# Transformer layer: two Strassen-style feed-forwards around gated attention branches

A Trainium2 kernel in Tile, and a series of changes to it. Each change is traced through the code, then its result is given.

The kernel runs a feed-forward block, a mixing stage with memory attention and eight attention units, and a second feed-forward block, on 512 rows of width 1024. Most matrix operands are split into a high and a low F32R part, and `mm3` accumulates three products in a PSUM bank taken by tag from `pp`. `ffn` forms seven products per item from sums of weight quadrants in `prep` and sums of activation quadrants in `combine`, and `run_jobs` prepares blocks ahead in a ring of six. The mixing stage interleaves attention steps, projections and gate products by the `PLAN_` strings, with the TensorE order there and inside each job of `run_jobs` fixed by `tc.manual_schedule`. Everything else is ordered by tile dependencies and by the slots of each tag.

## The inputs

The reference program's inputs, by name, type and shape:

~~~text
x: float32 [1, 512, 1024]
mem: float32 [1, 256, 1024]
ffn1_norm: float32 [1, 1024]
ffn1_wg: float32 [1, 1024, 2816]
ffn1_wu: float32 [1, 1024, 2816]
ffn1_wd: float32 [1, 2816, 1024]
mix_norm: float32 [1, 1024]
w_in: float32 [1, 1024, 3584]
a_q_norm: float32 [1, 64]
a_k_norm: float32 [1, 64]
a_lambda: float32 [1, 4, 64]
a_sub_norm: float32 [1, 128]
b_q_norm: float32 [1, 64]
b_k_norm: float32 [1, 64]
b_rel_bias: float32 [1, 8, 257]
mem_norm: float32 [1, 1024]
w_mem_kv: float32 [1, 1024, 1024]
c_q_norm: float32 [1, 128]
c_k_norm: float32 [1, 128]
w_gate: float32 [1, 1024, 3072]
b_gate: float32 [1, 3072]
w_branch: float32 [1, 3, 512, 1024]
w_out: float32 [1, 1024, 1024]
ffn2_norm: float32 [1, 1024]
ffn2_wg: float32 [1, 1024, 2816]
ffn2_wu: float32 [1, 1024, 2816]
ffn2_wd: float32 [1, 2816, 1024]
final_norm: float32 [1, 1024]
~~~

## The kernel

This version passes the check below. Parts that the changes do not touch are left out, as marked.

~~~python
import math
from contextlib import ExitStack
import numpy as np
import concourse.bass as bass
import concourse.tile as tile
from concourse import mybir
from concourse.masks import make_identity
from concourse._compat import with_exitstack
F32 = mybir.dt.float32
F32R = mybir.dt.float32r
AF = mybir.ActivationFunctionType
ALU = mybir.AluOpType
AX = mybir.AxisListType
PSUM = bass.MemoryType.PSUM
P = 128
D = 1024
S = 512
NT = S // P
ND = D // P
DFF = 2816
NF = DFF // P
NM = 256
NMT = NM // P
EPS = 1e-6
NEG = -1e30
AHEAD = 600
PLAN_C0 = "p4 c.qt p5 mk f6 c.sc f2 c.sc2 f2 c.qt f1 c.pt f1 c.pv"
PLAN_C = "c.sc f1 p2 u.ot c.ot p2 u.pt c.sc2 p2 u.qt p3 c.qt f1 u.sc f1 c.pt f1 u.pv f1 c.pv"
PLAN_A = "c.sc p2 c.ot c.sc2 p3 u.pt p2 u.qt u.ot p2 c.pt f2 u.sc f1 u.pv c.pv f3"
PLAN_B = "p5 u.pt p2 u.qt u.ot p2 f1 u.sc f1 u.pv f4"
PLAN_END = "p2 u.ot p1 u.pt p1 u.qt f1 u.sc f1 u.pv"
WARM = 32
CHUNKS = (4, 6, 6, 6)
HS = S // 2
LAMBDA_INIT = 0.8 - 0.6 * math.exp(-0.3 * 0)
C_SCALE = 128 ** -0.5
@with_exitstack
def layer_kernel(ctx: ExitStack, tc: tile.TileContext, a: dict, out: bass.AP):
    nc = tc.nc
    base = ctx.enter_context(tc.tile_pool(name="base", bufs=1))
    pp = ctx.enter_context(tc.tile_pool(name="pp", bufs=1, space=PSUM, reuse_waits="tile"))
    BANKS = {"s": 2, "g": 2, "p": 1, "o": 1, "t": 2}
    def f32(ap):
        return ap.bitcast(F32)
    def bank(tag):
        return pp.tile([P, 512], F32, tag=tag, name="ps_" + tag, bufs=BANKS[tag])
    turn = [0]
    def pair():
        tags = (("s", "s"), ("g", "g"), ("p", "o"))[turn[0] % 3]
        turn[0] += 1
        return [bank(t) for t in tags]
    def buf4k(name):
        return base.tile([P, 1024], F32, tag="raw", name=name, bufs=6)
    def split(raw, hi, lo, engine=None):
        nc.scalar.copy(out=hi, in_=raw)
        (engine or nc.vector).tensor_tensor(out=lo, in0=raw, in1=f32(hi), op=ALU.subtract)
    norm_pool = [None]
    def scratch(name):
        if isinstance(norm_pool[0], list):
            parts = norm_pool[0]
            parts.append(parts.pop(0))
            return parts[-1]
        pool, tag, bufs = norm_pool[0]
        return pool.tile([P, 1024], F32, tag=tag, name=name, bufs=bufs)
    def load(src, n):
        raw = buf4k("wraw")[:, :n]
        dst = raw
        if len(src.shape) == 3:
            dst = raw.rearrange("p (a b) -> p a b", a=src.shape[1])
        nc.sync.dma_start(out=dst, in_=src)
        return raw
    def weight(src, n, pool=None, tags=("whi", "wlo"), bufs=4, raw=None, engine=None):
        if raw is None:
            raw = load(src, n)
        hi, lo = ((pool or base).tile([P, 1024], F32R, tag=t, name=t, bufs=bufs)[:, :n] for t in tags)
        split(raw, hi, lo, engine)
        return hi, lo
    def mm3(ps, st, mv, first, last):
        nc.tensor.matmul(ps, lhsT=st[0], rhs=mv[0], start=first, stop=False)
        nc.tensor.matmul(ps, lhsT=st[0], rhs=mv[1], start=False, stop=False)
        return nc.tensor.matmul(ps, lhsT=st[1], rhs=mv[0], start=False, stop=last)
    def tiny(name, n=8, bufs=4):
        return base.tile([P, 8], F32, tag="y_" + name, name=name, bufs=bufs)[:, :n]
    def rsqrt(ms, who=""):
        n = ms.shape[-1]
        rs = tiny("rs" + who, n)
        nc.gpsimd.tensor_tensor(out=rs, in0=ms, in1=mhalf[:, :n], op=ALU.pow)
        return rs
    def rsqrt_mean(ss, n, inv, who):
        ms = tiny("ms" + who, n)
        nc.vector.tensor_scalar(out=ms, in0=ss, scalar1=inv, scalar2=EPS, op0=ALU.mult, op1=ALU.add)
        return rsqrt(ms, who)
    def load_gain(name):
        g = scratch("gain")
        nc.sync.dma_start(out=g, in_=a[name].partition_broadcast(P))
        return g[:, :512], g[:, 512:]
    def square_half(src, dump, ss):
        nc.scalar.activation(out=dump, in_=src, func=AF.Square, scale=1.0 / 32.0, accum_out=ss)
    def norm_half(xn, src, rs, gain, dh):
        d = slice(dh * 512, dh * 512 + 512)
        nc.vector.scalar_tensor_tensor(out=xn[:, d], in0=src[:, d], scalar=rs, in1=gain[dh],
                                       op0=ALU.mult, op1=ALU.mult)
    def transpose_half(xn, hh, hl, t, dh):
        ps = bank("t")
        for k in range(4):
            c = (dh * 4 + k) * P
            nc.tensor.transpose(ps[:, k * P:(k + 1) * P], xn[:, c:c + P], ident)
        cols = slice(t * P, (t + 1) * P)
        split(ps.rearrange("p (k t) -> p k t", k=4), hh[:, dh * 4:dh * 4 + 4, cols], hl[:, dh * 4:dh * 4 + 4, cols])
    def norm_T(src, ss, gain, h, t):
        ms = tiny("ms", 1)
        nc.vector.tensor_scalar(out=ms, in0=ss[:, 0:1], scalar1=EPS, scalar2=ss[:, 1:2], op0=ALU.add, op1=ALU.add)
        rs = rsqrt(ms)
        xn = scratch("xn")
        for dh in range(2):
            norm_half(xn, src, rs, gain, dh)
            transpose_half(xn, h[0], h[1], t, dh)
    def right_pool(name):
        return tc.tile_pool(name=name, bufs=1, side="right", reuse_waits="tile")
    def new_M(pool):
        mh, ml = (pool.tile([P, 7, 4, HS], F32R, name=n) for n in ("mhi", "mlo"))
        return {i: (mh[:, i - 1], ml[:, i - 1]) for i in range(1, 8)}
    quarters = [0]
    def quarter():
        quarters[0] += 1
        return base.tile([P, 1024], F32, tag=("w4", "kx")[quarters[0] % 2], name="quarter", bufs=2)
    def k4(ap):
        return ap.rearrange("p (k t) -> p k t", k=4)
    class Operands:
        def __init__(self, M, raw):
            self.M, self.raw = M, raw
        def rows(self, src, ss, gain, t):
            ms = tiny("ms", 1)
            nc.vector.tensor_scalar(out=ms, in0=ss[:, 0:1], scalar1=EPS, scalar2=ss[:, 1:2], op0=ALU.add, op1=ALU.add)
            rs = rsqrt(ms)
            xn = scratch("xn")
            for dh in range(2):
                norm_half(xn, src, rs, gain, dh)
                ps = bank("t")
                for k in range(4):
                    c = (dh * 4 + k) * P
                    nc.tensor.transpose(ps[:, k * P:(k + 1) * P], xn[:, c:c + P], ident)
                nc.scalar.copy(out=self.raw[dh][:, :, t * P:(t + 1) * P], in_=k4(ps))
            self.combine(t)
        def combine(self, t):
            M, (r0, r1) = self.M, self.raw
            sub = nc.vector.tensor_tensor
            cols, first = slice(t * P, (t + 1) * P), slice(t % 2 * P, (t % 2 + 1) * P)
            def part(i, raw, c):
                split(raw, M[i][0][:, :, c], M[i][1][:, :, c])
            if t < 2:
                part(1, r0[:, :, cols], cols)
                part(2, r1[:, :, cols], cols)
                return
            if t == 2:
                self.t1, self.t2 = k4(quarter()), k4(quarter())
            t1, t2 = self.t1, self.t2
            sub(out=t1[:, :, first], in0=r0[:, :, cols], in1=r0[:, :, first], op=ALU.subtract)
            sub(out=t2[:, :, first], in0=r1[:, :, cols], in1=t1[:, :, first], op=ALU.subtract)
            part(6, t2[:, :, first], first)
            if t == 3:
                lo, hi = slice(0, HS), slice(HS, S)
                split(t1, *M[5])
                t3, t4 = k4(quarter()), k4(quarter())
                sub(out=t3, in0=r1[:, :, hi], in1=r0[:, :, hi], op=ALU.subtract)
                split(t3, *M[7])
                sub(out=t4, in0=r1[:, :, lo], in1=t2, op=ALU.subtract)
                split(t4, *M[4])
                split(r1[:, :, hi], *M[3])
    def squares(src):
        ss = tiny("ss", 2)
        dump = scratch("sq")
        for dh in range(2):
            d = slice(dh * 512, dh * 512 + 512)
            square_half(src[:, d], dump[:, d], ss[:, dh:dh + 1])
        return ss
    Mp = right_pool("M1")
    M1 = new_M(Mp.__enter__())
    memp = tc.tile_pool(name="memp", bufs=1, reuse_waits="tile")
    norm_pool[0] = (memp.__enter__(), "norm", 3)
    x_dram = nc.dram_tensor("x_mid", (S, D), F32, kind="Internal").ap()
    x_sb = base.tile([P, NT, D], F32, tag="xy", name="x_sb")
    x_v = a["x"].rearrange("(t p) d -> p t d", p=P)
    w1_raw = []
    for t in range(NT):
        nc.sync.dma_start(out=x_sb[:, t, :], in_=x_v[:, t, :])
        if t == 0:
            gain1 = load_gain("ffn1_norm")
        elif t < 3:
            w1_raw.append(load(a["ffn1_w1"][0, t - 1], 1024))
    ident = base.tile([P, P], F32, name="ident")
    make_identity(nc, ident)
    identr = base.tile([P, P], F32R, name="identr")
    nc.vector.tensor_copy(out=identr, in_=ident)
    mhalf = base.tile([P, 8], F32, name="mhalf")
    nc.vector.memset(mhalf, -0.5)
    warm = bank("s")
    for _ in range(WARM):
        nc.tensor.transpose(warm[:, 0:P], ident, ident)
    def add_rows(x_sb, acc, t, dh, scale, after=None, after_half=None, sss={}):
        d = slice(dh * 512, dh * 512 + 512)
        nc.vector.scalar_tensor_tensor(out=x_sb[:, t, d], in0=acc, scalar=scale, in1=x_sb[:, t, d],
                                       op0=ALU.mult, op1=ALU.add)
        if after:
            if dh == 0:
                sss[t] = tiny("sst", 2)
            square_half(x_sb[:, t, d], acc, sss[t][:, dh:dh + 1])
            if dh == 1:
                after(t, sss[t])
            elif after_half:
                after_half(t)
    def add_product(x_sb, stat, nk, w, scale, after, rest_tags):
        chunks = [(k, 2) for k in range(0, nk, 2)]
        ntail = 3
# ... lines 215 to 217 left out
            def chunk(c, *where):
                k0, n = c
                src = w[k0 * P:(k0 + n) * P, d].rearrange("(k p) d -> p k d", p=P)
                return weight(src, n * 512, *where)
            def mms(t, c, wc):
                k0, n = c
                for k in range(n):
                    mm3(acc[t], stat(k0 + k, t), (wc[0][:, k * 512:k * 512 + 512], wc[1][:, k * 512:k * 512 + 512]),
                        k0 + k == 0, k0 + k == nk - 1)
# ... lines 227 to 237 left out
        def __init__(self, prep, run, blocks=1):
            self.prep, self.run, self.blocks = prep, run, blocks
    def run_jobs(jobs, ring):
        made = alive = 0
        for n, job in enumerate(jobs):
            while made < len(jobs) and (made <= n or alive + jobs[made].blocks <= ring):
                alive += jobs[made].blocks
                jobs[made].got = jobs[made].prep() if jobs[made].prep else None
                made += 1
            with tc.manual_schedule(engines={mybir.EngineType.PE}):
                job.run(job.got)
            alive -= job.blocks
    def ffn(pre, x_sb, M, fp, after, raws=None, before_last=None, after_half=None):
        w1 = a[pre + "_w1"]
        wd = a[pre + "_wd"]
        RING = 6
        spot = [0]
        def block(raw):
            spot[0] += 1
            if spot[0] % RING < 4:
                return weight(None, 1024, raw=raw)
            return weight(None, 1024, fp, ("fhi", "flo"), RING - 4, raw=raw)
        def mm7(ps, blk, m, first):
            for j in range(2):
                c = slice(j * HS, (j + 1) * HS)
                for k in range(4):
                    o = slice((j * 4 + k) * P, (j * 4 + k + 1) * P)
                    st, mv = tuple(w[:, o] for w in blk), tuple(v[:, k, :] for v in M[m])
                    for n, (x, y) in enumerate(((st[0], mv[0]), (st[0], mv[1]), (st[1], mv[0]))):
                        nc.tensor.matmul(ps[:, c], lhsT=x, rhs=y, start=first and j + k + n == 0,
                                         stop=k == 3 and n == 2, skip_group_check=True)
        class Item:
            def __init__(self, ft, G, g0, raws):
                self.ft, self.G, self.g0 = ft, G, g0
                self.raws = list(raws or [])
                self.pr = [None, None]
            def raw(self, i):
                while len(self.raws) <= i:
                    n = len(self.raws)
                    self.raws.append(load(w1[self.ft + n // 2, n % 2], 1024))
                return self.raws[i]
            def prep(self, p):
                add = nc.vector.tensor_tensor
                if p == 1:
                    return block(self.raw(0))
                if p == 2:
                    return block(self.raw(1))
                if p == 6:
                    self.s1, self.s2 = quarter(), quarter()
                    add(out=self.s1, in0=self.raw(2), in1=self.raw(3), op=ALU.add)
                    add(out=self.s2, in0=self.s1, in1=self.raw(0), op=ALU.subtract)
                    return block(self.s2)
                if p == 5:
                    got = block(self.s1)
                    self.s4 = quarter()
                    add(out=self.s4, in0=self.raw(1), in1=self.s2, op=ALU.subtract)
                    return got
                if p == 7:
                    s3 = quarter()
                    add(out=s3, in0=self.raw(0), in1=self.raw(2), op=ALU.subtract)
                    return block(s3)
                if p == 4:
                    return block(self.raw(3))
                return block(self.s4)
            def snap(self):
                v = fp.tile([P, 512], F32, tag="snap", name="snap", bufs=3)
                nc.scalar.copy(out=v, in_=self.y)
                return v
            def plus(self, ps, v):
                c = fp.tile([P, 512], F32, tag="cc", name="cc", bufs=3)
                nc.vector.tensor_tensor(out=c, in0=ps, in1=v, op=ALU.add)
                return c
            def gated(self, c, f, th):
                if self.pr[f] is None:
                    self.pr[f] = fp.tile([P, S], F32, tag="pr", name="pr", bufs=3)
                    self.n = 0
                sg = fp.tile([P, HS], F32, tag="sg", name="sg", bufs=2)
                nc.scalar.activation(out=sg, in_=c[:, :HS], func=AF.Silu)
                pr, cols = self.pr[f], slice(th * HS, (th + 1) * HS)
                nc.vector.tensor_tensor(out=pr[:, cols], in0=sg, in1=c[:, HS:], op=ALU.mult)
            def done(self, f):
                split(self.pr[f], *(v[:, self.g0 + f, :] for v in self.G))
            def run(self, p, blk):
                if p == 1:
                    self.y = bank("s")
                    mm7(self.y, blk, 1, True)
                    self.p1 = self.snap()
                elif p == 2:
                    x = bank("g")
                    mm7(x, blk, 2, True)
                    self.gated(self.plus(x, self.p1), 0, 0)
                elif p == 6:
                    mm7(self.y, blk, 6, False)
                    self.u2 = self.snap()
                elif p == 5:
                    self.z = bank("p" if self.ft // 2 % 2 else "o")
                    mm7(self.z, blk, 5, True)
                elif p == 7:
                    mm7(self.y, blk, 7, False)
                    self.u3 = self.snap()
                    self.gated(self.plus(self.z, self.u3), 1, 1)
                elif p == 4:
                    mm7(self.y, blk, 4, False)
                    self.gated(self.y, 1, 0)
                    self.done(1)
                else:
                    mm7(self.z, blk, 3, False)
                    self.gated(self.plus(self.z, self.u2), 0, 1)
                    self.done(0)
        def product(item, p):
            return Job(lambda: item.prep(p), lambda blk: item.run(p, blk))
        ft = 0
        for n, nf in enumerate(CHUNKS):
            last = n == len(CHUNKS) - 1
            G = [fp.tile([P, 6, S], F32R, tag=t, name=t) for t in ("gh", "gl")]
            items = [Item(ft + i, G, i, raws if ft + i == 0 else None) for i in range(0, nf, 2)]
            w = wd[ft * P:(ft + nf) * P, :]
            order = []
            if ft == 0:
                order += [(items[0], 1), (items[0], 2), (items[1], 1), (items[1], 2)]
            else:
                order += [(items[0], 1), (items[0], 2)]
            for i, item in enumerate(items):
                order += [(item, 6), (item, 5), (item, 7)]
                if i + 1 < len(items) and not (ft == 0 and i == 0):
                    order += [(items[i + 1], 1)]
                if ft == 0 and i == 0:
                    order += [(item, 4), (item, 3)]
                elif i + 1 < len(items):
                    order += [(item, 4), (item, 3), (items[i + 1], 2)]
            jobs = [product(*o) for o in order]
            end = [product(items[-1], 4), product(items[-1], 3)]
            z, other = ("p", "o") if (ft + nf) // 2 % 2 == 0 else ("o", "p")
            for dh in range(2):
                d = slice(dh * 512, dh * 512 + 512)
                acc = []
                def chunk(k, d=d):
                    return weight_block(w[k * P:(k + 2) * P, d].rearrange("(k p) d -> p k d", p=P))
                def weight_block(src):
                    return block(load(src, 1024))
                def mms(t, k0, wc, acc, G=G, nf=nf):
                    for k in range(k0, k0 + 2):
                        o = slice((k - k0) * 512, (k - k0) * 512 + 512)
                        mm3(acc[t], tuple(g[:, k, t * P:(t + 1) * P] for g in G), (wc[0][:, o], wc[1][:, o]),
                            k == 0, k == nf - 1)
                def banks(acc, dh=dh, z=z, other=other):
                    acc.extend(bank(t) for t in (("g", "g", "s", other) if dh == 0 else ("s", z, "g", "g")))
                if dh == 0 or not last:
                    def run(wc, k, acc=acc, mms=mms, banks=banks, nf=nf, dh=dh, last=last):
                        if k == 0:
                            banks(acc)
                        for t in range(NT):
                            mms(t, k, wc, acc)
                            if k == nf - 2:
                                add_rows(x_sb, acc[t], t, dh, 0.5, after if last else None, after_half)
                    for k in range(0, nf, 2):
                        jobs.append(Job(lambda k=k, chunk=chunk: chunk(k), lambda wc, k=k, run=run: run(wc, k)))
                        if dh == 0 and k == 0:
                            jobs += end
# ... lines 397 to 409 left out
    def new_G_as_raw(fp):
        return [fp.tile([P, 6, S], F32R, tag=t, name=t).bitcast(F32)[:, 0:4, :] for t in ("gh", "gl")]
    fpool = tc.tile_pool(name="ffn1", bufs=1, reuse_waits="tile")
# ... lines 413 to 417 left out
    def mem_rows():
# ... lines 419 to 421 left out
        mix_in["h"] = tuple(p.tile([P, ND, S], F32R, name=n) for n in ("hh", "hl"))
        mix_in["mTp"] = right_pool("mTp")
        p = mix_in["mTp"].__enter__()
        mix_in["mT"] = [p.tile([P, ND, NM], F32R, name=n) for n in ("mh", "ml")]
# ... lines 426 to 430 left out
    def row_mix(t, ss):
        if t == 0:
            mix_in["g"] = load_gain("mix_norm")
        norm_T(x_sb[:, t, :], ss, mix_in["g"], mix_in["h"], t)
        nc.sync.dma_start(out=x_dram[t * P:(t + 1) * P, :], in_=x_sb[:, t, :])
    ffn("ffn1", x_sb, M1, fp, row_mix, raws=w1_raw, before_last=mem_rows)
    h2, mT = mix_in["h"], mix_in["mT"]
    fpool.__exit__(None, None, None)
    memp.__exit__(None, None, None)
    memp = tc.tile_pool(name="memw", bufs=1, reuse_waits="tile")
    mem_pool = memp.__enter__()
    def heads(ap, n):
        return ap.rearrange("p (h d) -> p h d", h=n)
    def rows_product(acc, actT, w, c0, **where):
        for c in range(4):
            wc = weight(w[c * 256:(c + 1) * 256, c0:c0 + 512].rearrange("(k p) n -> p k n", p=P), 1024, **where)
            for t, ps in enumerate(acc):
                for j in range(2):
                    k, o = 2 * c + j, slice(j * 512, j * 512 + 512)
                    mm3(ps, tuple(m[:, k, t * P:(t + 1) * P] for m in actT), (wc[0][:, o], wc[1][:, o]),
                        k == 0, k == ND - 1)
        return acc
    def head_norm(src, dst, sq):
        nh, hd = src.shape[1], src.shape[2]
        nc.scalar.activation(out=sq, in_=src, func=AF.Square)
        ss = tiny("hss", nh)
        nc.vector.tensor_reduce(out=ss, in_=sq, axis=AX.X, op=ALU.add)
        rs = rsqrt_mean(ss, nh, 1.0 / hd, "h")
        nc.vector.tensor_tensor(out=dst, in0=src, in1=rs.unsqueeze(2).broadcast_to([P, nh, hd]), op=ALU.mult)
    def norm4(ps, yn, sq, gain):
        head_norm(heads(ps, 4), heads(yn, 4), heads(sq, 4))
        v = heads(yn, 4)
        nc.vector.tensor_tensor(out=v, in0=v, in1=gain.unsqueeze(1).broadcast_to([P, 4, 128]), op=ALU.mult)
        return yn
    def heads_T(yn, dst, cols):
        ps = bank("t")
        for h in range(4):
            nc.tensor.transpose(ps[:, h * P:(h + 1) * P], yn[:, h * P:(h + 1) * P], ident)
        split(heads(ps, 4), dst[0][:, :, cols], dst[1][:, :, cols])
    mem_w = dict(pool=mem_pool, tags=("mwh", "mwl"), bufs=2)
    gcq = mem_pool.tile([P, P], F32, name="gcq")
    nc.sync.dma_start(out=gcq, in_=a["c_q_norm"].partition_broadcast(P))
    mkT = [base.tile([P, 4, NM], F32R, tag="w4", name=n, bufs=2) for n in ("mkh", "mkl")]
    mv_ps = rows_product([bank("s") for _ in range(NMT)], mT, a["w_mem_kv"], 512, **mem_w)
    mv = base.tile([P, NMT, 512], F32, tag="kx", name="mv", bufs=2)
    for t in range(NMT):
        nc.scalar.copy(out=mv[:, t, :], in_=mv_ps[t])
    mk_ps = rows_product([bank("s") for _ in range(NMT)], mT, a["w_mem_kv"], 0, **mem_w)
    cq_ps = rows_product([bank(t) for t in ("p", "g", "g", "o")], h2, a["w_in"], 3072)
    y_sb = base.tile([P, ND, S], F32, tag="xy", name="y_sb")
    c_rows = y_sb[:, ND - NT:, :]
    for t in range(NT):
        sq = mem_pool.tile([P, 512], F32, tag="mk", name="cqsq", bufs=3)
        norm4(cq_ps[t], c_rows[:, t, :], sq, gcq)
    lam = mem_pool.tile([P, 512], F32, tag="mk", name="lam", bufs=3)
    la = lam[:, 0:256].rearrange("p (u v d) -> p u v d", u=2, v=2)
    nc.sync.dma_start(out=la, in_=a["a_lambda"].rearrange("(u v) d -> u v d", u=2).partition_broadcast(P))
    lp = heads(lam[:, 256:384], 2)
    nc.vector.tensor_tensor(out=lp, in0=la[:, :, 0, :], in1=la[:, :, 1, :], op=ALU.mult)
    le = base.tile([P, 4], F32, name="le")
    nc.vector.tensor_reduce(out=le[:, 0:2], in_=lp, axis=AX.X, op=ALU.add)
    nc.scalar.activation(out=le[:, 0:2], in_=le[:, 0:2], func=AF.Exp)
    nlam = le[:, 2:3]
    nc.vector.tensor_scalar(out=nlam, in0=le[:, 1:2], scalar1=-LAMBDA_INIT, scalar2=le[:, 0:1],
                            op0=ALU.add, op1=ALU.subtract)
    memp.__exit__(None, None, None)
    mix_in["mTp"].__exit__(None, None, None)
    norm_pool[0] = (base, "raw", 6)
    mix_o = tc.tile_pool(name="mixo", bufs=1, reuse_waits="tile")
    mo = mix_o.__enter__()
    mix = tc.tile_pool(name="mix", bufs=1, reuse_waits="tile")
    mp = mix.__enter__()
    def bcast(name, src, n):
        g = mp.tile([P, n], F32, name=name)
        nc.sync.dma_start(out=g, in_=src.partition_broadcast(P))
        return g
    gck = bcast("gck", a["c_k_norm"], 128)
    gsub = bcast("gsub", a["a_sub_norm"], 128)
    nc.vector.tensor_scalar(out=gsub, in0=gsub, scalar1=1.0 - LAMBDA_INIT, scalar2=None, op0=ALU.mult)
    gb = mp.tile([P, 2, 64], F32, name="gb")
    ga = mp.tile([P, 2, 64], F32, name="ga")
    for g, pre in ((ga, "a"), (gb, "b")):
        nc.sync.dma_start(out=g[:, 0, :], in_=a[pre + "_q_norm"].partition_broadcast(P))
        nc.sync.dma_start(out=g[:, 1, :], in_=a[pre + "_k_norm"].partition_broadcast(P))
        nc.vector.tensor_scalar(out=g[:, 0, :], in0=g[:, 0, :], scalar1=0.125, scalar2=None, op0=ALU.mult)
    cg = mp.tile([P, NT, 2, 64], F32, name="cg")
    sg = mp.tile([P, NT, 2, 64], F32, name="sg")
    rope = a["rope"].rearrange("(t p) c j -> p t c j", p=P)
    for c in range(2):
        nc.sync.dma_start(out=cg[:, :, c, :], in_=rope[:, :, 0, :])
        nc.sync.dma_start(out=sg[:, :, c, :], in_=rope[:, :, 1, :])
        nc.gpsimd.tensor_tensor(out=cg[:, :, c, :], in0=cg[:, :, c, :],
                                in1=ga[:, c, :].unsqueeze(1).broadcast_to([P, NT, 64]), op=ALU.mult)
        for hf in range(2):
            o, i = slice(hf * 32, hf * 32 + 32), slice(32 - hf * 32, 64 - hf * 32)
            nc.gpsimd.tensor_tensor(out=sg[:, :, c, o], in0=sg[:, :, c, o],
                                    in1=ga[:, c, i].unsqueeze(1).broadcast_to([P, NT, 32]), op=ALU.mult)
    hb = mp.tile([P, 24], F32, name="hb")
    with nc.allow_non_contiguous_dma(reason="3072 words, once"):
        nc.sync.dma_start(out=hb, in_=a["b_gate"].rearrange("(n p) -> p n", p=P))
    nc.vector.tensor_scalar(out=hb, in0=hb, scalar1=0.5, scalar2=None, op0=ALU.mult)
    def p_tile(name):
        return mp.tile([P, 512], F32, tag="p", name=name, bufs=4)
    with tc.high_priority(offset=AHEAD):
        mk = [norm4(mk_ps[t], p_tile("mk"), p_tile("mksq"), gck) for t in range(NMT)]
    def mk_transposed():
        with tc.high_priority(offset=AHEAD):
            for t in range(NMT):
                heads_T(mk[t], mkT, slice(t * P, (t + 1) * P))
    def pT_tile(name):
        return mp.tile([P, 512], F32, tag="pT", name=name, bufs=2)
    def proj_rows(ps, chunks, t, n):
        cols = slice(t * P, (t + 1) * P)
        for k in range(ND):
            w = chunks[k // 2]
            o = slice((k % 2) * n, (k % 2) * n + n)
            mm3(ps[:, :n], (h2[0][:, k, cols], h2[1][:, k, cols]), (w[0][:, o], w[1][:, o]), k == 0, k == ND - 1)
            yield
    def new_oT(name):
        return (mo.tile([P, 4, S], F32R, tag="oh", name=name + "h", bufs=2),
                mo.tile([P, 4, S], F32R, tag="ol", name=name + "l", bufs=2))
    def p_transposed(pt, n):
        ps = bank("t")
        for j in range(n):
            nc.tensor.transpose(ps[:, j * P:(j + 1) * P], pt[:, j * P:(j + 1) * P], ident)
        pT = pT_tile("pT")
        nc.scalar.copy(out=pT[:, :n * P], in_=ps[:, :n * P])
        return pT
    class MemStep:
        def __init__(self, i):
            self.i = i
            self.qs = slice(i * P, (i + 1) * P)
        def qt(self):
            self.cq = [mp.tile([P, 4, P], F32R, tag="gt", name=n, bufs=2) for n in ("cqh", "cql")]
            heads_T(c_rows[:, self.i, :], self.cq, slice(0, P))
        def sc(self):
            self.sum = tiny("csum", 4)
            self.pts = []
            self.scores(0)
        def sc2(self):
            self.scores(1)
        def scores(self, hp):
            s_ps = bank("g")
            sv = heads(s_ps, 2)
            for j in range(2):
# ... lines 576 to 585 left out
            self.pts.append(pt)
        def pt(self):
            self.pT = [p_transposed(pt, 4) for pt in self.pts]
        def pv(self):
            self.o = bank("s")
            for hp, pT in enumerate(self.pT):
# ... lines 592 to 600 left out
        def ot(self):
            ps = bank("t")
            for h in range(4):
                nc.tensor.transpose(ps[:, h * P:(h + 1) * P], self.ot_sb[:, h * P:(h + 1) * P], ident)
            split(heads(ps, 4), oc[0][:, :, self.qs], oc[1][:, :, self.qs])
    class Unit:
        def __init__(self, u):
            self.u, self.isa = u, u < 4
            self.ws = None
        def start(self):
            self.ws = [weight(a["w_u"][self.u, c], 768) for c in range(4)]
            self.qk = mo.tile([P, 4, S], F32R, tag="qk", name="qk", bufs=2)
            self.kx = base.tile([P, 2, S], F32R, tag="kx", name="kx", bufs=2)
            self.v = mp.tile([P, NT, P], F32, tag="vt", name="vt", bufs=2)
            if not self.isa:
                self.wb = base.tile([P, 2, 512], F32, tag="w4", name="wb", bufs=2)
                for c in range(2):
                    nc.sync.dma_start(out=self.wb[:, c, :], in_=a["relb"][(self.u - 4) * 2 + c])
                nc.gpsimd.memset(self.wb[0:64, :, 448:512], NEG)
    class UnitStep:
        def __init__(self, unit, i):
            self.un, self.i = unit, i
            self.qs = slice(i * P, (i + 1) * P)
        def proj(self):
            un, t = self.un, self.i
            if t == 0:
                un.start()
            ps = bank("p")
            yield from proj_rows(ps, un.ws, t, 384)
            with tc.high_priority(offset=AHEAD):
                x = heads(ps[:, 0:256], 4)
                sq = mp.tile([P, 4, 64], F32, tag="squ", name="squ", bufs=2)
                nc.scalar.activation(out=sq, in_=x, func=AF.Square)
                nc.scalar.copy(out=un.v[:, t, :], in_=ps[:, 256:384])
                ss = tiny("hss", 4)
                nc.vector.tensor_reduce(out=ss, in_=sq, axis=AX.X, op=ALU.add)
                rs = rsqrt_mean(ss, 4, 1.0 / 64, "h")
                y2 = mp.tile([P, 4, 64], F32, tag="y2", name="y2", bufs=2)
                xq, y2q = (v.rearrange("p (g c) d -> p g c d", g=2) for v in (x, y2))
                def rep(tab):
                    return tab.unsqueeze(2).broadcast_to([P, 2, 2, tab.shape[-1]])
                if un.isa:
                    yb = mp.tile([P, 4, 64], F32, tag="yb", name="yb", bufs=2)
                    ybq = yb.rearrange("p (g c) d -> p g c d", g=2)
                    for hf in range(2):
                        o, i = slice(hf * 32, hf * 32 + 32), slice(32 - hf * 32, 64 - hf * 32)
                        nc.vector.tensor_tensor(out=ybq[:, :, :, o], in0=xq[:, :, :, i], in1=rep(sg[:, t, :, o]),
                                                op=ALU.mult)
                    nc.vector.tensor_tensor(out=y2q, in0=xq, in1=rep(cg[:, t, :, :]), op=ALU.mult)
                    nc.vector.tensor_tensor(out=y2, in0=y2, in1=yb, op=ALU.add)
                else:
                    nc.vector.tensor_tensor(out=y2q, in0=xq, in1=rep(gb), op=ALU.mult)
                nc.vector.tensor_tensor(out=y2, in0=y2, in1=rs.unsqueeze(2).broadcast_to([P, 4, 64]), op=ALU.mult)
                hl = mp.tile([P, 4, 3, 64], F32R, tag="hl3", name="hl3", bufs=2)
                nc.scalar.copy(out=hl[:, :, 0, :], in_=y2)
                nc.vector.tensor_tensor(out=hl[:, :, 1, :], in0=y2, in1=f32(hl[:, :, 0, :]), op=ALU.subtract)
                nc.scalar.copy(out=hl[:, 2:4, 2, :], in_=y2[:, 2:4, :])
            self.hl = hl
        def qt(self):
            un, hl, qs = self.un, self.hl, self.qs
            p1 = bank("t")
# ... lines 662 to 669 left out
            nc.vector.tensor_copy(out=un.kx[:, :, qs], in_=heads(p2[:, 0:256], 2))
        def sc(self):
            un, i, qs = self.un, self.i, self.qs
            nk = (i + 1) * P
# ... lines 674 to 696 left out
            if un.isa:
# ... lines 698 to 702 left out
                self.pts = [p0]
        def pt(self):
            self.pT = [p_transposed(pt, self.i + 1) for pt in self.pts]
        def pv(self):
# ... lines 707 to 713 left out
            self.ot_sb = ot = mp.tile([P, P], F32, tag="ot", name="ot", bufs=3)
# ... lines 715 to 724 left out
        def ot(self):
            un = self.un
            ps = self.o[:, P:2 * P]
            nc.tensor.transpose(ps, self.ot_sb, ident)
            split(ps, *(v[:, un.u % 4, self.qs] for v in oTs[un.u // 4]))
    def weight_blocks(src):
        for c in range(src.shape[0]):
            raw = load(src[c], 768)
            hi = mp.tile([P, 768], F32R, tag="fh", name="fh", bufs=2)
            lo = mp.tile([P, 768], F32R, tag="fl", name="fl", bufs=2)
            split(raw, hi, lo)
            for j in range(6):
                yield hi[:, j * P:(j + 1) * P], lo[:, j * P:(j + 1) * P]
    def gate(n, d, ws, dst):
        ps = bank("g")
        for k in range(ND):
            mm3(ps, next(ws), (h2[0][:, k, :], h2[1][:, k, :]), k == 0, k == ND - 1)
            if k == ND - 1:
                nc.scalar.activation(out=dst, in_=ps, func=AF.Tanh, scale=0.5, bias=hb[:, n * ND + d:n * ND + d + 1])
            yield
    def branch(d, ws, oT, g, first, done):
        ps = bank("g")
        for k in range(4):
            mm3(ps, next(ws), tuple(v[:, k, :] for v in oT), k == 0, k == 3)
            if k == 3:
                y = y_sb[:, d, :]
                nc.vector.scalar_tensor_tensor(out=g, in0=g, scalar=1.0, in1=ps, op0=ALU.add, op1=ALU.mult)
                if not first:
                    nc.gpsimd.tensor_tensor(out=y, in0=y, in1=g, op=ALU.add)
                if done:
                    done(d)
            yield
    def gates_first(n):
        ws = weight_blocks(a["w_gf"])
        for d in range(ND):
            yield from gate(n, d, ws, y_sb[:, d, :])
        for d in range(ND):
            yield from branch(d, ws, oc, y_sb[:, d, :], True, None)
    def gate_pieces(n, done=None):
        ws = weight_blocks(a["w_gb"][n])
        for d0 in range(0, ND, 2):
            gts = [mp.tile([P, S], F32, tag="gt", name="gt", bufs=2) for _ in range(2)]
            for j, gt in enumerate(gts):
                yield from gate(n, d0 + j, ws, gt)
            for j, gt in enumerate(gts):
                yield from branch(d0 + j, ws, oTs[n], gt, False, done)
    def advance(gen, n):
        for _ in range(n):
            next(gen, None)
    oc = new_oT("oc")
    oTs = []
    nxt = {"c": {"qt": "sc", "sc": "sc2", "sc2": "pt", "pt": "pv", "pv": "ot"},
           "u": {"qt": "sc", "sc": "pt", "pt": "pv", "pv": "ot"}}
    todo = {(kind, stage): [] for kind in "cu" for stage in ("qt", "sc", "sc2", "pt", "pv", "ot")}
    def due(kind, stage):
        most = 1 if stage == "qt" and kind == "c" else NT
        steps = todo[kind, stage][:most]
        del todo[kind, stage][:most]
        for st in steps:
            with tc.high_priority(offset=AHEAD):
                getattr(st, stage)()
            if stage in nxt[kind]:
                todo[kind, nxt[kind][stage]].append(st)
    def born(kind, step):
        todo[kind, "qt"].append(step)
    def run(step, plan):
        work = {"p": step.proj() if step else fill, "f": fill}
        for item in plan.split():
            if item == "mk":
                mk_transposed()
            elif "." in item:
                due(*item.split("."))
            else:
                advance(work[item[0]], int(item[1:]))
        if step:
            born("u", step)
    yT = []
    def y_done(d):
        if d == 0:
            yT.append(new_oT("y"))
        if d == 4:
            yT.append([mo.tile([P, 4, S], F32R, tag="qk", name=n, bufs=2) for n in ("yh", "yl")])
        yh, yl = (v[:, d % 4, :] for v in yT[d // 4])
        nc.scalar.mul(out=yh, in_=y_sb[:, d, :], mul=0.5)
        nc.vector.scalar_tensor_tensor(out=yl, in0=y_sb[:, d, :], scalar=0.5, in1=f32(yh),
                                       op0=ALU.mult, op1=ALU.subtract)
    def fillers():
        yield from gates_first(2)
        yield from gate_pieces(0)
        yield from gate_pieces(1, y_done)
    with tc.manual_schedule(engines={mybir.EngineType.PE}):
        for i in range(NT):
            born("c", MemStep(i))
        fill = fillers()
        for u in range(8):
            un = Unit(u)
            for i in range(NT):
                if u in (0, 4) and i == 2:
                    oTs.append(new_oT("o" + "ab"[u // 4]))
                run(UnitStep(un, i), (PLAN_C0 if i == 0 else PLAN_C) if u == 0 else PLAN_A if u < 4 else PLAN_B)
        for _ in range(3):
            run(None, PLAN_END)
# ... lines 827 to 834 left out
    ops = Operands(M2, [rp.tile([P, 4, S], F32, name=n) for n in ("raw0", "raw1")])
    x_sb = base.tile([P, NT, D], F32, tag="xy", name="x_sb")
# ... lines 837 to 839 left out
    def row_ffn(t, ss):
        if t == 0:
            parts = [mo.tile([P, NT, 512], F32, tag=tag, name="norms", bufs=2) for tag in ("oh", "ol")]
            parts = [v.rearrange("p a b -> p (a b)")[:, o:o + 1024] for v in parts for o in (0, 1024)]
            norm_pool[0] = parts[:1]
            ffn_in["g"] = load_gain("ffn2_norm")
            norm_pool[0] = parts[1:]
        ops.rows(x_sb[:, t, :], ss, ffn_in["g"], t)
# ... lines 848 to 852 left out
    fpool = tc.tile_pool(name="ffn2", bufs=1, reuse_waits="tile")
    fp = fpool.__enter__()
    gf = []
    def row_half(t):
        if t == 0:
            gf.extend(load_gain("final_norm"))
        v = x_sb[:, t, :512]
        nc.gpsimd.tensor_tensor(out=v, in0=v, in1=gf[0], op=ALU.mult)
    def row_out(t, ss):
        ms = tiny("ms", 1)
        nc.vector.tensor_scalar(out=ms, in0=ss[:, 0:1], scalar1=EPS, scalar2=ss[:, 1:2], op0=ALU.add, op1=ALU.add)
        rs = rsqrt(ms)
        xn = scratch("xn")
        nc.scalar.mul(out=xn[:, :512], in_=x_sb[:, t, :512], mul=rs)
        nc.sync.dma_start(out=out[t * P:(t + 1) * P, :512], in_=xn[:, :512])
        norm_half(xn, x_sb[:, t, :], rs, gf, 1)
        nc.scalar.dma_start(out=out[t * P:(t + 1) * P, 512:], in_=xn[:, 512:])
# ... lines 870 to 872 left out
def _rope_table():
    half = 32
    inv = np.float32(10000.0) ** (-np.arange(half, dtype=np.float32) / np.float32(half))
    ang = np.arange(S, dtype=np.float32)[:, None] * inv.astype(np.float32)[None, :]
    c, s = np.cos(ang).astype(np.float32), np.sin(ang).astype(np.float32)
    return np.ascontiguousarray(np.stack([np.concatenate([c, c], 1), np.concatenate([-s, s], 1)], 1))
# ... lines 879 to 903 left out
def kernel(**inputs):
# ... lines 905 to 908 left out
    for name, v in _layout(inputs).items():
        arrays[f"in_{name}"] = v
        aps[name] = nc.dram_tensor(f"in_{name}", v.shape, mybir.dt.from_np(v.dtype), kind="ExternalInput").ap()
    out = nc.dram_tensor("out", (S, D), F32, kind="ExternalOutput").ap()
# ... lines 913 to 917 left out
~~~

## The check

Each version is built for the chip and then run in the instruction-level simulator with its race detector on. The run must end, and the outputs must be finite and agree with the reference within bounds. A version can fail by a data race (a PSUM bank conflict among them), a semaphore race, a deadlock, NaN or inf, wrong values, a read of memory that it has not written, or a refusal by the build. The simulator fills memory that was never written with NaN and refuses most reads of bytes that still belong to an earlier tile. Tile gives a tile its slot at its first write; tiles of one tag take their slots in the order in which the code first writes them, while other ready work may be reordered; a deadlock over slots is found when the kernel is built.

## Change 1, to the kernel above

~~~diff
--- before.py
+++ after.py
@@ -468,14 +468,15 @@
             nc.tensor.transpose(ps[:, h * P:(h + 1) * P], yn[:, h * P:(h + 1) * P], ident)
         split(heads(ps, 4), dst[0][:, :, cols], dst[1][:, :, cols])
     mem_w = dict(pool=mem_pool, tags=("mwh", "mwl"), bufs=2)
-    gcq = mem_pool.tile([P, P], F32, name="gcq")
-    nc.sync.dma_start(out=gcq, in_=a["c_q_norm"].partition_broadcast(P))
+    gck, gcq = (mem_pool.tile([P, P], F32, name="gc" + n) for n in "kq")
+    for g, n in ((gck, "k"), (gcq, "q")):
+        nc.sync.dma_start(out=g, in_=a[f"c_{n}_norm"].partition_broadcast(P))
     mkT = [base.tile([P, 4, NM], F32R, tag="w4", name=n, bufs=2) for n in ("mkh", "mkl")]
-    mv_ps = rows_product([bank("s") for _ in range(NMT)], mT, a["w_mem_kv"], 512, **mem_w)
-    mv = base.tile([P, NMT, 512], F32, tag="kx", name="mv", bufs=2)
+    mk_ps = rows_product([bank("s") for _ in range(NMT)], mT, a["w_mem_kv"], 0, **mem_w)
     for t in range(NMT):
-        nc.scalar.copy(out=mv[:, t, :], in_=mv_ps[t])
-    mk_ps = rows_product([bank("s") for _ in range(NMT)], mT, a["w_mem_kv"], 0, **mem_w)
+        yn = mem_pool.tile([P, 512], F32, tag="mk", name="mk", bufs=3)
+        sq = mem_pool.tile([P, 512], F32, tag="mk", name="mksq", bufs=3)
+        heads_T(norm4(mk_ps[t], yn, sq, gck), mkT, slice(t * P, (t + 1) * P))
     cq_ps = rows_product([bank(t) for t in ("p", "g", "g", "o")], h2, a["w_in"], 3072)
     y_sb = base.tile([P, ND, S], F32, tag="xy", name="y_sb")
     c_rows = y_sb[:, ND - NT:, :]
@@ -493,6 +494,10 @@
     nlam = le[:, 2:3]
     nc.vector.tensor_scalar(out=nlam, in0=le[:, 1:2], scalar1=-LAMBDA_INIT, scalar2=le[:, 0:1],
                             op0=ALU.add, op1=ALU.subtract)
+    mv_ps = rows_product([bank("s") for _ in range(NMT)], mT, a["w_mem_kv"], 512, **mem_w)
+    mv = base.tile([P, NMT, 512], F32, tag="kx", name="mv", bufs=2)
+    for t in range(NMT):
+        nc.scalar.copy(out=mv[:, t, :], in_=mv_ps[t])
     memp.__exit__(None, None, None)
     mix_in["mTp"].__exit__(None, None, None)
     norm_pool[0] = (base, "raw", 6)
~~~

The change loads gck and gcq into mem_pool, computes, norms and transposes the mk product into mkT first, and moves the mv product after nlam. Two things are to be checked: whether every reader of mk_ps, the later mk list included, can finish before mv_ps needs its "s" banks, and whether the "mk" tag's three slots free in time for yn, sq, cqsq and lam.

`BANKS` gives "s" two banks, and `mk_ps` takes both. They are read by `norm4` in the new loop, and again by `mk = [norm4(mk_ps[t], p_tile("mk"), p_tile("mksq"), gck) for t in range(NMT)]`, which the diff keeps. Both banks stay held until that list has run. The mv product now stands between the two, so its first matmul waits for an "s" bank.

The list writes `p_tile("mksq")` from `mp`. That pool is entered after `memp.__exit__` and the exit of `mTp`, so its tiles take over space from closed pools and wait for the former tiles there. `high_priority` only advances ready work. The mv product is the last user of `mwh`, `mwl` and `mT`: its first two chunks hold both slots of "mwh", its third chunk waits for one, and only matmuls that lack an "s" bank would free them. The list likely waits for mv, and mv waits for the list.

In "mk", `sq`, `yn`, `sq` fill three slots and the second `yn` follows the first reduction. Neither those tiles nor `cqsq` and `lam` need mv. The "s" circle alone stops the build.

Verdict: it deadlocks.

Result: the version deadlocked.

~~~text
DeadlockException: Deadlock detected!
Tile mwh_4462 (needed by I-4464, InstTensorCopy from kernel.py::55) is waiting for a slot of tag 'mwh' (without tag= or offset=, a tile's tag is its name) of pool 'memw' (bufs=2); all of that tag's slots are held by mwh_4426, mwh_4444.
Tile wb_6905 (needed by I-6906, InstDMACopy from kernel.py::623) is waiting for a slot of tag 'w4' of pool 'base' (bufs=2); all of that tag's slots are held by mkh_4138, mkl_4139.
Tile x_sb_9436 (needed by I-9437, InstDMACopy from kernel.py::843) is waiting for a slot of tag 'xy' of pool 'base' (bufs=1); all of that tag's slots are held by y_sb_4374.
Tile ps_s_4422 (needed by I-4430, InstMatmult from kernel.py::79) is waiting for a slot of tag 's' of pool 'pp' (bufs=2); all of that tag's slots are held by ps_s_4140, ps_s_4141.
[cut]
~~~

## Change 2, to the kernel above

This one passes the check and is taken as given; a later change starts from it.

~~~diff
--- before.py
+++ after.py
@@ -468,8 +468,9 @@
             nc.tensor.transpose(ps[:, h * P:(h + 1) * P], yn[:, h * P:(h + 1) * P], ident)
         split(heads(ps, 4), dst[0][:, :, cols], dst[1][:, :, cols])
     mem_w = dict(pool=mem_pool, tags=("mwh", "mwl"), bufs=2)
-    gcq = mem_pool.tile([P, P], F32, name="gcq")
-    nc.sync.dma_start(out=gcq, in_=a["c_q_norm"].partition_broadcast(P))
+    gck, gcq = (mem_pool.tile([P, P], F32, name="gc" + n) for n in "kq")
+    for g, n in ((gck, "k"), (gcq, "q")):
+        nc.sync.dma_start(out=g, in_=a[f"c_{n}_norm"].partition_broadcast(P))
     mkT = [base.tile([P, 4, NM], F32R, tag="w4", name=n, bufs=2) for n in ("mkh", "mkl")]
     mv_ps = rows_product([bank("s") for _ in range(NMT)], mT, a["w_mem_kv"], 512, **mem_w)
     mv = base.tile([P, NMT, 512], F32, tag="kx", name="mv", bufs=2)
~~~

## Change 3, to the kernel above

~~~diff
--- before.py
+++ after.py
@@ -269,36 +269,38 @@
         class Item:
             def __init__(self, ft, G, g0, raws):
                 self.ft, self.G, self.g0 = ft, G, g0
-                self.raws = list(raws or [])
+                self.raws = dict(enumerate(raws or []))
                 self.pr = [None, None]
+            def quadrant(self, i):
+                return w1[self.ft + i // 2, i % 2]
             def raw(self, i):
-                while len(self.raws) <= i:
-                    n = len(self.raws)
-                    self.raws.append(load(w1[self.ft + n // 2, n % 2], 1024))
+                if i not in self.raws:
+                    self.raws[i] = load(self.quadrant(i), 1024)
                 return self.raws[i]
+            def total(self, i, j):
+                v = quarter()
+                nc.sync.dma_start(out=v, in_=self.quadrant(i))
+                nc.gpsimd.dma_start(out=v, in_=self.quadrant(j), accum_op=ALU.add)
+                return v
             def prep(self, p):
-                add = nc.vector.tensor_tensor
                 if p == 1:
+                    self.s1 = self.total(2, 3)
                     return block(self.raw(0))
                 if p == 2:
+                    self.s3 = self.total(2, 0)
                     return block(self.raw(1))
+                if p == 5:
+                    return block(self.s1)
                 if p == 6:
-                    self.s1, self.s2 = quarter(), quarter()
-                    add(out=self.s1, in0=self.raw(2), in1=self.raw(3), op=ALU.add)
-                    add(out=self.s2, in0=self.s1, in1=self.raw(0), op=ALU.subtract)
-                    return block(self.s2)
-                if p == 5:
+                    nc.vector.tensor_tensor(out=self.s1, in0=self.s1, in1=self.raw(0), op=ALU.add)
                     got = block(self.s1)
-                    self.s4 = quarter()
-                    add(out=self.s4, in0=self.raw(1), in1=self.s2, op=ALU.subtract)
+                    nc.gpsimd.dma_start(out=self.s1, in_=self.quadrant(1), accum_op=ALU.add)
                     return got
                 if p == 7:
-                    s3 = quarter()
-                    add(out=s3, in0=self.raw(0), in1=self.raw(2), op=ALU.subtract)
-                    return block(s3)
+                    return block(self.s3)
                 if p == 4:
                     return block(self.raw(3))
-                return block(self.s4)
+                return block(self.s1)
             def snap(self):
                 v = fp.tile([P, 512], F32, tag="snap", name="snap", bufs=3)
                 nc.scalar.copy(out=v, in_=self.y)
@@ -307,7 +309,7 @@
                 c = fp.tile([P, 512], F32, tag="cc", name="cc", bufs=3)
                 nc.vector.tensor_tensor(out=c, in0=ps, in1=v, op=ALU.add)
                 return c
-            def gated(self, c, f, th):
+            def gated(self, c, f, th, sign=1.0):
                 if self.pr[f] is None:
                     self.pr[f] = fp.tile([P, S], F32, tag="pr", name="pr", bufs=3)
                     self.n = 0
~~~

The change forms the ffn weight sums with accumulating DMAs into quarter tiles, updates s1 in place, and gives gated a sign parameter. Two things are to be checked: whether s1 holds the sum of quadrants 2 and 3 when prep splits it for product 5, and whether the signs of the new sums match the operands combine writes into M and the outputs gated receives.

The order `(item, 6), (item, 5), (item, 7)` is unchanged, and `run_jobs` calls `prep` in it. Write q0 to q3 for the quadrants. `prep(1)` makes `s1` = q2 + q3. `prep(6)` adds `raw(0)` into the same tile, splits it, and then a DMA adds `quadrant(1)`. Conflicting accesses to one tile keep their written order, so `block(self.s1)` for product 5 splits q0 + q1 + q2 + q3 instead of q2 + q3.

`combine` is untouched: with r0 and r1 split into lo and hi columns, M[6] is t2 = r1hi − r0hi + r0lo and M[7] is r1hi − r0hi. The old sums held q0, −q0 and q0 in products 1, 6 and 7, so in bank `y` q0 met r0lo − t2 + r1hi − r0hi = 0. All three now hold +q0, and q0 meets 2·t2. `gated` never reads `sign`, and no call passes it.

Both faults first reach an output in the same call, `self.gated(self.plus(self.z, self.u3), 1, 1)`: `z` carries the wrong product 5, and `u3` the wrong signs. The hidden values are wrong.

Verdict: it gives wrong values.

Result: the version gave wrong values.

~~~text
output 0 (1, 512, 1024): relative error 1.411e+00 (under 2e-2 is asked for); farthest at (0, 212, 903): -127.30889892578125 for 165.87217712402344
~~~

## Change 4, on top of change 2

~~~diff
--- before.py
+++ after.py
@@ -24,7 +24,7 @@
 EPS = 1e-6
 NEG = -1e30
 AHEAD = 600
-PLAN_C0 = "p4 c.qt p5 mk f6 c.sc f2 c.sc2 f2 c.qt f1 c.pt f1 c.pv"
+PLAN_C0 = "p2 c.qt p2 c.sc p2 f4 c.sc2 p3 f2 c.qt f2 c.pt f4 c.pv"
 PLAN_C = "c.sc f1 p2 u.ot c.ot p2 u.pt c.sc2 p2 u.qt p3 c.qt f1 u.sc f1 c.pt f1 u.pv f1 c.pv"
 PLAN_A = "c.sc p2 c.ot c.sc2 p3 u.pt p2 u.qt u.ot p2 c.pt f2 u.sc f1 u.pv c.pv f3"
 PLAN_B = "p5 u.pt p2 u.qt u.ot p2 f1 u.sc f1 u.pv f4"
@@ -472,11 +472,11 @@
     for g, n in ((gck, "k"), (gcq, "q")):
         nc.sync.dma_start(out=g, in_=a[f"c_{n}_norm"].partition_broadcast(P))
     mkT = [base.tile([P, 4, NM], F32R, tag="w4", name=n, bufs=2) for n in ("mkh", "mkl")]
-    mv_ps = rows_product([bank("s") for _ in range(NMT)], mT, a["w_mem_kv"], 512, **mem_w)
-    mv = base.tile([P, NMT, 512], F32, tag="kx", name="mv", bufs=2)
+    mk_ps = rows_product([bank("s") for _ in range(NMT)], mT, a["w_mem_kv"], 0, **mem_w)
     for t in range(NMT):
-        nc.scalar.copy(out=mv[:, t, :], in_=mv_ps[t])
-    mk_ps = rows_product([bank("s") for _ in range(NMT)], mT, a["w_mem_kv"], 0, **mem_w)
+        yn = mem_pool.tile([P, 512], F32, tag="mk", name="mk", bufs=3)
+        sq = mem_pool.tile([P, 512], F32, tag="mk", name="mksq", bufs=3)
+        heads_T(norm4(mk_ps[t], yn, sq, gck), mkT, slice(t * P, (t + 1) * P))
     cq_ps = rows_product([bank(t) for t in ("p", "g", "g", "o")], h2, a["w_in"], 3072)
     y_sb = base.tile([P, ND, S], F32, tag="xy", name="y_sb")
     c_rows = y_sb[:, ND - NT:, :]
@@ -494,6 +494,10 @@
     nlam = le[:, 2:3]
     nc.vector.tensor_scalar(out=nlam, in0=le[:, 1:2], scalar1=-LAMBDA_INIT, scalar2=le[:, 0:1],
                             op0=ALU.add, op1=ALU.subtract)
+    mv_ps = rows_product([bank("s") for _ in range(NMT)], mT, a["w_mem_kv"], 512, **mem_w)
+    mv = base.tile([P, NMT, 512], F32, tag="kx", name="mv", bufs=2)
+    for t in range(NMT):
+        nc.scalar.copy(out=mv[:, t, :], in_=mv_ps[t])
     memp.__exit__(None, None, None)
     mix_in["mTp"].__exit__(None, None, None)
     norm_pool[0] = (base, "raw", 6)
@@ -505,7 +509,6 @@
         g = mp.tile([P, n], F32, name=name)
         nc.sync.dma_start(out=g, in_=src.partition_broadcast(P))
         return g
-    gck = bcast("gck", a["c_k_norm"], 128)
     gsub = bcast("gsub", a["a_sub_norm"], 128)
     nc.vector.tensor_scalar(out=gsub, in0=gsub, scalar1=1.0 - LAMBDA_INIT, scalar2=None, op0=ALU.mult)
     gb = mp.tile([P, 2, 64], F32, name="gb")
@@ -532,12 +535,6 @@
     nc.vector.tensor_scalar(out=hb, in0=hb, scalar1=0.5, scalar2=None, op0=ALU.mult)
     def p_tile(name):
         return mp.tile([P, 512], F32, tag="p", name=name, bufs=4)
-    with tc.high_priority(offset=AHEAD):
-        mk = [norm4(mk_ps[t], p_tile("mk"), p_tile("mksq"), gck) for t in range(NMT)]
-    def mk_transposed():
-        with tc.high_priority(offset=AHEAD):
-            for t in range(NMT):
-                heads_T(mk[t], mkT, slice(t * P, (t + 1) * P))
     def pT_tile(name):
         return mp.tile([P, 512], F32, tag="pT", name=name, bufs=2)
     def proj_rows(ps, chunks, t, n):
@@ -791,9 +788,7 @@
     def run(step, plan):
         work = {"p": step.proj() if step else fill, "f": fill}
         for item in plan.split():
-            if item == "mk":
-                mk_transposed()
-            elif "." in item:
+            if "." in item:
                 due(*item.split("."))
             else:
                 advance(work[item[0]], int(item[1:]))
~~~

The change normalises and transposes mk into mkT before the cq product, moves the mv product after nlam, drops mk_transposed, and reorders PLAN_C0. Two things are to be checked: whether the "mk" slots and "s" banks are released before their next tiles need them, and whether the "g" banks suffice when PLAN_C0 runs c.sc2 with a gate accumulation open.

`mk_ps` takes both "s" banks. Its readers are the Square and the multiply in `head_norm`, called in the loop just below; the later list and `mk_transposed` are gone. `mv_ps` can therefore take both banks after `nlam`, and two copies empty them while `memp` and `mTp` are still open. The "mk" writes come as sq, yn, sq, yn, four `cqsq`, `lam`. The second yn takes the slot of the first sq, whose last reader is `tensor_reduce`. Each yn ends with the transposes in `heads_T`, and each `cqsq` with its reduction. None of them needs mv.

The two "g" banks of `cq_ps` are emptied by `norm4` into `c_rows`. `c.sc` takes one of them, and `f4` opens the first gate in the other with 4 of its 8 steps. `s_ps` is local to `scores`, so its readers are issued there, before later TensorE work, and `c.sc2` gets the bank of `c.sc` while the gate keeps its own. The gate ends at 4 + 2 + 2 = 8 steps, before the last `f4` opens the next. The plan still totals p9 and f12, and the second `c.qt` follows `c.sc2`, so "gt" is free.

Verdict: it passes the check.

Result: the version passed the check.

## Change 5, on top of change 4

~~~diff
--- before.py
+++ after.py
@@ -144,7 +144,7 @@
             self.combine(t)
         def combine(self, t):
             M, (r0, r1) = self.M, self.raw
-            sub = nc.vector.tensor_tensor
+            sub, neg = nc.vector.tensor_tensor, nc.vector.scalar_tensor_tensor
             cols, first = slice(t * P, (t + 1) * P), slice(t % 2 * P, (t % 2 + 1) * P)
             def part(i, raw, c):
                 split(raw, M[i][0][:, :, c], M[i][1][:, :, c])
@@ -155,8 +155,9 @@
             if t == 2:
                 self.t1, self.t2 = k4(quarter()), k4(quarter())
             t1, t2 = self.t1, self.t2
-            sub(out=t1[:, :, first], in0=r0[:, :, cols], in1=r0[:, :, first], op=ALU.subtract)
-            sub(out=t2[:, :, first], in0=r1[:, :, cols], in1=t1[:, :, first], op=ALU.subtract)
+            sub(out=t1[:, :, first], in0=r0[:, :, first], in1=r0[:, :, cols], op=ALU.subtract)
+            neg(out=t2[:, :, first], in0=r1[:, :, cols], scalar=-1.0, in1=t1[:, :, first], op0=ALU.mult,
+                op1=ALU.subtract)
             part(6, t2[:, :, first], first)
             if t == 3:
                 lo, hi = slice(0, HS), slice(HS, S)
@@ -164,7 +165,7 @@
                 t3, t4 = k4(quarter()), k4(quarter())
                 sub(out=t3, in0=r1[:, :, hi], in1=r0[:, :, hi], op=ALU.subtract)
                 split(t3, *M[7])
-                sub(out=t4, in0=r1[:, :, lo], in1=t2, op=ALU.subtract)
+                neg(out=t4, in0=r1[:, :, lo], scalar=-1.0, in1=t2, op0=ALU.mult, op1=ALU.subtract)
                 split(t4, *M[4])
                 split(r1[:, :, hi], *M[3])
     def squares(src):
@@ -269,36 +270,39 @@
         class Item:
             def __init__(self, ft, G, g0, raws):
                 self.ft, self.G, self.g0 = ft, G, g0
-                self.raws = list(raws or [])
+                self.raws = dict(enumerate(raws or []))
                 self.pr = [None, None]
+            def quadrant(self, i):
+                return w1[self.ft + i // 2, i % 2]
             def raw(self, i):
-                while len(self.raws) <= i:
-                    n = len(self.raws)
-                    self.raws.append(load(w1[self.ft + n // 2, n % 2], 1024))
+                if i not in self.raws:
+                    self.raws[i] = load(self.quadrant(i), 1024)
                 return self.raws[i]
+            def total(self, i, j):
+                v = quarter()
+                nc.sync.dma_start(out=v, in_=self.quadrant(i))
+                nc.gpsimd.dma_start(out=v, in_=self.quadrant(j), accum_op=ALU.add)
+                return v
             def prep(self, p):
-                add = nc.vector.tensor_tensor
                 if p == 1:
+                    self.s1 = self.total(2, 3)
                     return block(self.raw(0))
                 if p == 2:
+                    self.s3 = self.total(2, 0)
                     return block(self.raw(1))
                 if p == 6:
-                    self.s1, self.s2 = quarter(), quarter()
-                    add(out=self.s1, in0=self.raw(2), in1=self.raw(3), op=ALU.add)
-                    add(out=self.s2, in0=self.s1, in1=self.raw(0), op=ALU.subtract)
-                    return block(self.s2)
+                    self.s2 = quarter()
+                    nc.vector.tensor_tensor(out=self.s2, in0=self.s1, in1=self.raw(0), op=ALU.add)
+                    got = block(self.s2)
+                    nc.gpsimd.dma_start(out=self.s2, in_=self.quadrant(1), accum_op=ALU.add)
+                    return got
                 if p == 5:
-                    got = block(self.s1)
-                    self.s4 = quarter()
-                    add(out=self.s4, in0=self.raw(1), in1=self.s2, op=ALU.subtract)
-                    return got
+                    return block(self.s1)
                 if p == 7:
-                    s3 = quarter()
-                    add(out=s3, in0=self.raw(0), in1=self.raw(2), op=ALU.subtract)
-                    return block(s3)
+                    return block(self.s3)
                 if p == 4:
                     return block(self.raw(3))
-                return block(self.s4)
+                return block(self.s2)
             def snap(self):
                 v = fp.tile([P, 512], F32, tag="snap", name="snap", bufs=3)
                 nc.scalar.copy(out=v, in_=self.y)
@@ -307,14 +311,15 @@
                 c = fp.tile([P, 512], F32, tag="cc", name="cc", bufs=3)
                 nc.vector.tensor_tensor(out=c, in0=ps, in1=v, op=ALU.add)
                 return c
-            def gated(self, c, f, th):
+            def gated(self, c, f, th, sign=1.0):
                 if self.pr[f] is None:
                     self.pr[f] = fp.tile([P, S], F32, tag="pr", name="pr", bufs=3)
                     self.n = 0
                 sg = fp.tile([P, HS], F32, tag="sg", name="sg", bufs=2)
-                nc.scalar.activation(out=sg, in_=c[:, :HS], func=AF.Silu)
+                nc.scalar.activation(out=sg, in_=c[:, :HS], func=AF.Silu, scale=sign)
                 pr, cols = self.pr[f], slice(th * HS, (th + 1) * HS)
-                nc.vector.tensor_tensor(out=pr[:, cols], in0=sg, in1=c[:, HS:], op=ALU.mult)
+                nc.vector.scalar_tensor_tensor(out=pr[:, cols], in0=c[:, HS:], scalar=sign, in1=sg, op0=ALU.mult,
+                                               op1=ALU.mult)
             def done(self, f):
                 split(self.pr[f], *(v[:, self.g0 + f, :] for v in self.G))
             def run(self, p, blk):
@@ -335,10 +340,10 @@
                 elif p == 7:
                     mm7(self.y, blk, 7, False)
                     self.u3 = self.snap()
-                    self.gated(self.plus(self.z, self.u3), 1, 1)
+                    self.gated(self.plus(self.z, self.u3), 1, 1, -1.0)
                 elif p == 4:
                     mm7(self.y, blk, 4, False)
-                    self.gated(self.y, 1, 0)
+                    self.gated(self.y, 1, 0, -1.0)
                     self.done(1)
                 else:
                     mm7(self.z, blk, 3, False)
~~~

The change builds ffn weight sums with accumulating DMAs, puts s2 in its own quarter, negates operands in combine, and applies a sign in gated. Two things are to be checked: whether a slot of its tag is free when s2 is first written with s1 still to be read, and whether the signs in combine, prep and gated together give the original products.

`quarter()` alternates between two tags of two slots. After the four calls of `combine`, the calls of `ffn` start on "kx". The first four are `s1` and `s3` of item 0 and `s1` and `s3` of item 1; the fifth is `s2` of item 0. Calls 1, 3 and 5 share "kx", so both slots hold an `s1` when `s2` is first written. The add that writes `s2` reads item 0's `s1`, and product 5 splits that tile after it, so this slot cannot come free.

Item 1's `s1` is last read by the block of its product 5. `spot[0] % RING < 4` sends block calls 4, 5, 10 and 11 to "fhi": item 1's product 2, item 0's product 6, item 1's products 6 and 5. Tiles of one tag are first written in that order, so call 11 stands behind call 5, which splits the `s2` that has no slot. The circle is closed.

The signs agree: `combine` negates t1, t2 and t4, the f = 1 outputs arrive negated, and `gated` applies −1.0 to both factors. The build still has no slot for `s2`.

Verdict: it deadlocks.

Result: the version deadlocked.

~~~text
DeadlockException: Deadlock detected!
Tile quarter_283 (needed by I-284, InstTensorTensor from kernel.py::295) is waiting for a slot of tag 'kx' of pool 'base' (bufs=2); all of that tag's slots are held by quarter_251, quarter_265.
Tile quarter_936 (needed by I-937, InstDMACopy from kernel.py::283) is waiting for a slot of tag 'w4' of pool 'base' (bufs=2); all of that tag's slots are held by quarter_274, quarter_436.
Tile wraw_930 (needed by I-931, InstDMACopy from kernel.py::70) is waiting for a slot of tag 'raw' of pool 'base' (bufs=6); all of that tag's slots are held by wraw_543, wraw_581, wraw_654, wraw_688, wraw_729, wraw_74.
Tile ps_t_3911 (needed by I-3912, InstMatmult from kernel.py::107) is waiting for a slot of tag 't' of pool 'pp' (bufs=2); all of that tag's slots are held by ps_t_3884, ps_t_3892.
[cut]
~~~

## Change 6, on top of change 4

~~~diff
--- before.py
+++ after.py
@@ -144,7 +144,7 @@
             self.combine(t)
         def combine(self, t):
             M, (r0, r1) = self.M, self.raw
-            sub = nc.vector.tensor_tensor
+            sub, neg = nc.vector.tensor_tensor, nc.vector.scalar_tensor_tensor
             cols, first = slice(t * P, (t + 1) * P), slice(t % 2 * P, (t % 2 + 1) * P)
             def part(i, raw, c):
                 split(raw, M[i][0][:, :, c], M[i][1][:, :, c])
@@ -155,8 +155,9 @@
             if t == 2:
                 self.t1, self.t2 = k4(quarter()), k4(quarter())
             t1, t2 = self.t1, self.t2
-            sub(out=t1[:, :, first], in0=r0[:, :, cols], in1=r0[:, :, first], op=ALU.subtract)
-            sub(out=t2[:, :, first], in0=r1[:, :, cols], in1=t1[:, :, first], op=ALU.subtract)
+            sub(out=t1[:, :, first], in0=r0[:, :, first], in1=r0[:, :, cols], op=ALU.subtract)
+            neg(out=t2[:, :, first], in0=r1[:, :, cols], scalar=-1.0, in1=t1[:, :, first], op0=ALU.mult,
+                op1=ALU.subtract)
             part(6, t2[:, :, first], first)
             if t == 3:
                 lo, hi = slice(0, HS), slice(HS, S)
@@ -164,7 +165,7 @@
                 t3, t4 = k4(quarter()), k4(quarter())
                 sub(out=t3, in0=r1[:, :, hi], in1=r0[:, :, hi], op=ALU.subtract)
                 split(t3, *M[7])
-                sub(out=t4, in0=r1[:, :, lo], in1=t2, op=ALU.subtract)
+                neg(out=t4, in0=r1[:, :, lo], scalar=-1.0, in1=t2, op0=ALU.mult, op1=ALU.subtract)
                 split(t4, *M[4])
                 split(r1[:, :, hi], *M[3])
     def squares(src):
@@ -269,36 +270,38 @@
         class Item:
             def __init__(self, ft, G, g0, raws):
                 self.ft, self.G, self.g0 = ft, G, g0
-                self.raws = list(raws or [])
+                self.raws = dict(enumerate(raws or []))
                 self.pr = [None, None]
+            def quadrant(self, i):
+                return w1[self.ft + i // 2, i % 2]
             def raw(self, i):
-                while len(self.raws) <= i:
-                    n = len(self.raws)
-                    self.raws.append(load(w1[self.ft + n // 2, n % 2], 1024))
+                if i not in self.raws:
+                    self.raws[i] = load(self.quadrant(i), 1024)
                 return self.raws[i]
+            def total(self, i, j):
+                v = quarter()
+                nc.sync.dma_start(out=v, in_=self.quadrant(i))
+                nc.gpsimd.dma_start(out=v, in_=self.quadrant(j), accum_op=ALU.add)
+                return v
             def prep(self, p):
-                add = nc.vector.tensor_tensor
                 if p == 1:
+                    self.s1 = self.total(2, 3)
                     return block(self.raw(0))
                 if p == 2:
+                    self.s3 = self.total(2, 0)
                     return block(self.raw(1))
+                if p == 5:
+                    return block(self.s1)
                 if p == 6:
-                    self.s1, self.s2 = quarter(), quarter()
-                    add(out=self.s1, in0=self.raw(2), in1=self.raw(3), op=ALU.add)
-                    add(out=self.s2, in0=self.s1, in1=self.raw(0), op=ALU.subtract)
-                    return block(self.s2)
-                if p == 5:
+                    nc.vector.tensor_tensor(out=self.s1, in0=self.s1, in1=self.raw(0), op=ALU.add)
                     got = block(self.s1)
-                    self.s4 = quarter()
-                    add(out=self.s4, in0=self.raw(1), in1=self.s2, op=ALU.subtract)
+                    nc.gpsimd.dma_start(out=self.s1, in_=self.quadrant(1), accum_op=ALU.add)
                     return got
                 if p == 7:
-                    s3 = quarter()
-                    add(out=s3, in0=self.raw(0), in1=self.raw(2), op=ALU.subtract)
-                    return block(s3)
+                    return block(self.s3)
                 if p == 4:
                     return block(self.raw(3))
-                return block(self.s4)
+                return block(self.s1)
             def snap(self):
                 v = fp.tile([P, 512], F32, tag="snap", name="snap", bufs=3)
                 nc.scalar.copy(out=v, in_=self.y)
@@ -307,7 +310,7 @@
                 c = fp.tile([P, 512], F32, tag="cc", name="cc", bufs=3)
                 nc.vector.tensor_tensor(out=c, in0=ps, in1=v, op=ALU.add)
                 return c
-            def gated(self, c, f, th):
+            def gated(self, c, f, th, sign=1.0):
                 if self.pr[f] is None:
                     self.pr[f] = fp.tile([P, S], F32, tag="pr", name="pr", bufs=3)
                     self.n = 0
@@ -335,10 +338,10 @@
                 elif p == 7:
                     mm7(self.y, blk, 7, False)
                     self.u3 = self.snap()
-                    self.gated(self.plus(self.z, self.u3), 1, 1)
+                    self.gated(self.plus(self.z, self.u3), 1, 1, -1.0)
                 elif p == 4:
                     mm7(self.y, blk, 4, False)
-                    self.gated(self.y, 1, 0)
+                    self.gated(self.y, 1, 0, -1.0)
                     self.done(1)
                 else:
                     mm7(self.z, blk, 3, False)
@@ -358,7 +361,7 @@
             else:
                 order += [(items[0], 1), (items[0], 2)]
             for i, item in enumerate(items):
-                order += [(item, 6), (item, 5), (item, 7)]
+                order += [(item, 5), (item, 6), (item, 7)]
                 if i + 1 < len(items) and not (ft == 0 and i == 0):
                     order += [(items[i + 1], 1)]
                 if ft == 0 and i == 0:
~~~

The change builds ffn weight sums with accumulating DMAs, updates s1 in place, negates operands in combine, passes a sign to gated, and runs product 5 before 6. Two things are to be checked: whether each block of s1 is split before s1's next update and after its previous one, and whether gated's outputs carry the sign that the new sums and operands require.

`order` now lists products 5, 6, 7, and 4 and 3 come after them. `prep(1)` makes `s1` = q2 + q3, and `prep(5)` splits that sum. `prep(6)` adds `raw(0)`, splits q0 + q2 + q3, and then the DMA adds `quadrant(1)`; product 3 splits all four. These are accesses to one tile, kept in written order, so every split sees its intended sum.

With lo and hi for the column halves, let T = r1hi − r0hi + r0lo. `combine` now gives M[6] = −T and M[4] = T − r1lo. After products 1, 6 and 7 bank `y` holds q0·r0lo − (q0 + q2 + q3)·T + (q0 + q2)·(r1hi − r0hi) = −q2·r0lo − q3·T. Product 4 turns this into −(q2·r0lo + q3·r1lo). `z` + `u3` is negated likewise, so both f = 1 calls pass −1.0.

The body of `gated` never reads `sign`: `func=AF.Silu` has no scale, and the multiply takes `c[:, HS:]` as it is. For gate g and up value u it forms silu(−g)·(−u) = g·u·σ(−g) instead of g·u·σ(g). Half of the hidden rows in both blocks are wrong.

Verdict: it gives wrong values.

Result: the version gave wrong values.

~~~text
output 0 (1, 512, 1024): relative error 1.407e+00 (under 2e-2 is asked for); farthest at (0, 341, 735): -111.68121337890625 for 152.01071166992188
~~~
